# A change to a kernel

A Trainium2 kernel in raw Bass. Each change is traced through the code before it is run; then its result is given, and at the end why.

## The inputs

From the reference program:

~~~python
D_MODEL = 1024
BATCH = 1
SEQ = 128
DEPTH = 1
DEC_BATCH = 1
DEC_SEQ = 512
PAST_LEN = 128
GRID_W = 64
CONV_DIM = 512
CONV_WIDTH = 31
NA_HEADS = 8
HEAD_DIM = 64
NA_DIM = NA_HEADS * HEAD_DIM
NA_KH = 8
NA_KW = 16
NA_QB = 16
NA_KB = NA_QB + NA_KW
NA_NCB = GRID_W // NA_QB
FNET_GROUPS = 4
FNET_DIM = 512
FNET_GROUP_DIM = FNET_DIM // FNET_GROUPS
N_BRANCHES = 3
IN_DIM = 2 * CONV_DIM + 3 * NA_DIM + FNET_DIM + N_BRANCHES * D_MODEL
SPLITS = (2 * CONV_DIM, 2 * CONV_DIM + NA_DIM, 2 * CONV_DIM + 2 * NA_DIM, 2 * CONV_DIM + 3 * NA_DIM, 2 * CONV_DIM + 3 * NA_DIM + FNET_DIM)
N_EXPERTS = 16
CAPACITY_FACTOR = 2
D_EXPERT = 1024
CTX_Q_BLOCK = 128
EPS = 1e-6
NEG_INF = -1e30
kernel_name = 'hybrid_diffusion_trunk_step'
_drawn_inputs = setup_inputs
def setup_inputs(seed: int = 0) -> dict:
    key = jax.random.key(seed)
    ks = jax.random.split(key, 26)
    D = D_MODEL
    return {
        'x_prompt': _normal(ks[0], (BATCH, SEQ, D), 1.0),
        'x_sample': _normal(ks[1], (DEC_BATCH, DEC_SEQ, D), 1.0),
        'cache_k': _normal(ks[2], (DEC_BATCH, DEPTH, PAST_LEN, NA_HEADS, HEAD_DIM), 1.0),
        'cache_v': _normal(ks[3], (DEC_BATCH, DEPTH, PAST_LEN, NA_HEADS, HEAD_DIM), 1.0),
        'c': _normal(ks[4], (DEC_BATCH, D), 1.0),
        'c_ctx': _normal(ks[5], (D,), 1.0),
        'w_ada': _normal(ks[6], (DEPTH, D, 6 * D), 0.5 * D ** -0.5),
        'b_ada': _normal(ks[7], (DEPTH, 6 * D), 0.02),
        'norm1_g': 1.0 + _normal(ks[8], (DEPTH, D), 0.05),
        'w_in': _normal(ks[9], (DEPTH, D, IN_DIM), D ** -0.5),
        'conv_w': _normal(ks[10], (DEPTH, CONV_WIDTH, CONV_DIM), CONV_WIDTH ** -0.5),
        'conv_b': _normal(ks[11], (DEPTH, CONV_DIM), 0.02),
        'conv_ln_g': 1.0 + _normal(ks[12], (DEPTH, CONV_DIM), 0.05),
        'conv_ln_b': _normal(ks[13], (DEPTH, CONV_DIM), 0.02),
        'w_conv_out': _normal(ks[14], (DEPTH, CONV_DIM, D), CONV_DIM ** -0.5),
        'rpb': _normal(ks[15], (DEPTH, NA_HEADS, 2 * NA_KH - 1, 2 * NA_KW - 1), 0.1),
        'w_na_out': _normal(ks[16], (DEPTH, NA_DIM, D), NA_DIM ** -0.5),
        'w_fnet': _normal(ks[17], (DEPTH, FNET_DIM, D), FNET_DIM ** -0.5),
        'w_out': _normal(ks[18], (DEPTH, D, D), D ** -0.5),
        'norm2_g': 1.0 + _normal(ks[19], (DEPTH, D), 0.05),
        'w_router': _normal(ks[20], (DEPTH, D, N_EXPERTS), D ** -0.5),
        'b_router': _normal(ks[21], (DEPTH, N_EXPERTS), 0.01),
        'w_e_gate': _normal(ks[22], (DEPTH, N_EXPERTS, D, D_EXPERT), D ** -0.5),
        'w_e_up': _normal(ks[23], (DEPTH, N_EXPERTS, D, D_EXPERT), D ** -0.5),
        'w_e_down': _normal(ks[24], (DEPTH, N_EXPERTS, D_EXPERT, D), D_EXPERT ** -0.5),
        'final_norm_g': 1.0 + _normal(ks[25], (D,), 0.05),
    }
def setup_inputs(seed=0):
    import zlib
    import numpy as np
    out = dict(_drawn_inputs(seed))
    spreads = {}
    factors = {'cache_k': 5.701,
     'cache_v': 4.771,
     'conv_b': 8.0,
     'conv_ln_g': 8.0,
     'conv_ln_b': 8.0,
     'rpb': 64.0,
     'norm2_g': 5.252,
     'b_router': 8.0}
    for name, (base, spread) in spreads.items():
        noise = np.random.default_rng([zlib.crc32(name.encode()), seed]).standard_normal(out[name].shape)
        drawn = base * np.exp(spread * noise) if base else spread * noise
        out[name] = __import__('jax').numpy.asarray(drawn.astype(out[name].dtype))
    for name, factor in factors.items():
        out[name] = (out[name] * factor).astype(out[name].dtype)
    return out
~~~

## The kernel

This version passes the check below. Parts that the changes do not touch are left out, as marked.

~~~python
from contextlib import ExitStack
import numpy as np
import concourse.bass as bass
from concourse import mybir
F32 = mybir.dt.float32
F32R = mybir.dt.float32r
U32 = mybir.dt.uint32
ALU = mybir.AluOpType
ACT = mybir.ActivationFunctionType
AX = mybir.AxisListType.X
P = 128
D = 1024
DC = D // P
NP, NS = 128, 512
T = NP + NS
TT = T // P
TH = T // 2
H, DH = 8, 64
GW = 64
# ... lines 20 to 24 left out
E_N = 16
FE = 1024
CAP_S, CAP_P = 2 * NS // E_N, 2 * NP // E_N
M_E = CAP_S + CAP_P
EPS = 1e-6
UN = 2048
SCALE = DH ** -0.5
BW = 48
RPL = 32 + 120 * BW
# ... lines 34 to 36 left out
Y_N = Y_S + NS
# ... lines 38 to 64 left out
TILE_ORDER = [1, 2, 3, 4, 0]
JOBS += [("out", u, t) for u in range(4) for t in TILE_ORDER]
IN_JOBS = [("u2", 0), ("q", 4), ("k", 6), ("v", 8), ("f", 10), ("g0", 12), ("g1", 16), ("g2", 20)]
J_OF = {j: n for n, j in enumerate(JOBS)}
BY_DVE = ("f", "uv", "fnet", "na", "conv", "out")
# ... lines 70 to 83 stand in the diff
KB = [0, 8, 24, 32]
VARIANT = [0, 1, 1, 2]
U_OFF = [16, 8, 8, 0]
def trunk(nc, a, outs, consts, scratch):
    y_prompt, y_sample, new_k, new_v = outs
# ... lines 89 to 107 left out
    with ExitStack() as ctx:
        def sem(name):
            return ctx.enter_context(nc.semaphore(name))
        def place(stack, name, shape, dt=F32):
            return stack.enter_context(nc.sbuf_tensor(name, shape, dt))
        ident = place(ctx, "ident", [P, P])
# ... lines 114 to 125 left out
        idxT = place(ctx, "idxT", [M_E, E_N], U32)
        gateT = place(ctx, "gateT", [M_E, E_N])
        idx_g = place(ctx, "idx_g", [M_E, 1], U32)
        idx_s = place(ctx, "idx_s", [M_E, 1], U32)
        with ExitStack() as p1:
            wring = place(p1, "wring", [P, 2, UN])
            hring = place(p1, "hring", [P, 2, UN], F32R)
            lring = place(p1, "lring", [P, 2, UN], F32R)
# ... lines 134 to 138 left out
            with ExitStack() as t1:
                vw = place(t1, "vw", [P, 2, 2, 512])
                bm = place(t1, "bm", [P, 2, 8, 32])
                sp = place(t1, "sp", [P, 2, 384])
# ... lines 143 to 149 left out
            with ExitStack() as t3:
                place(t3, "before", [P, 2560])
                h3 = place(t3, "h3", [P, UN], F32R)
                l3 = place(t3, "l3", [P, UN], F32R)
            fa = place(p1, "fa", [P, 17648])
        X = xg_f[:, :].rearrange("p (t d) -> p t d", t=TT)
        G = xg_f[:, :].rearrange("p (b t) -> p b t", b=DC)
# ... lines 157 to 160 left out
        K = fa[:, 5120:7680].rearrange("p (c t) -> p c t", c=CB)
        Bt = fa[:, 7680:10752].rearrange("p (h r u) -> p h r u", h=H, r=8)
        M = fa[:, 5120:10240].rearrange("p (b t) -> p b t", b=DC)
        U = fa[:, 10752:10752 + CB * U_N].rearrange("p (c t) -> p c t", c=CB)
        Y = fa[:, 13492:13492 + CB * Y_N].rearrange("p (c t) -> p c t", c=CB)
# ... lines 166 to 171 left out
        modall = xg_f[0:2, 0:4 * D]
        bias24 = fa[0:24, 1600:1856]
        pick24 = fa[0:24, 1856:1904].rearrange("p (u g) -> p u g", g=2)
        c2 = fa[0:2, 13492:13492 + D]
# ... lines 176 to 186 left out
        X2 = fa[:, 0:TT * D].rearrange("p (t d) -> p t d", t=TT)
# ... lines 188 to 196 left out
        br = fa[0:1, SM + 1168:SM + 1184]
        lgs = fa[:, SM + 960:SM + 1040].rearrange("p (t e) -> p t e", t=TT)
        aff = fa[:, SM + 880:SM + 960].rearrange("p (t e) -> p t e", t=TT)
        affT = fa[0:E_N, SM:SM + T]
        vals = fa[0:E_N, SM + 640:SM + 720]
# ... lines 202 to 216 stand in the diff
        fgbc = fa[:, 10752:11776]
        bank = [ctx.enter_context(nc.psum_tensor(f"bank{i}", [P, 512], F32)) for i in range(8)]
        def job_bank(n):
            return bank[n % 2][:, :], bank[2 + n % 2][:, 0:P]
        def job_halves(n):
            return (slice(0, TH), bank[n % 2][:, 0:TH]), (slice(TH, T), bank[2 + n % 2][:, 0:TH])
        s_cst = sem("s_cst"); s_x = sem("s_x"); s_cast = sem("s_cast")
        s_rpad = sem("s_rpad"); s_rpb1 = sem("s_rpb1"); s_rpb2 = sem("s_rpb2"); s_bt = sem("s_bt")
        s_w = [sem(f"s_w{i}") for i in range(5)]
        s_hi = sem("s_hi"); s_lov = sem("s_lov"); s_lop = sem("s_lop")
        s_job = sem("s_job"); s_ja = sem("s_ja"); s_jd = sem("s_jd")
        s_turn = sem("s_turn"); s_turned = sem("s_turned"); s_c4 = sem("s_c4")
        s_ada = sem("s_ada"); s_rows4 = sem("s_rows4"); s_mrow = sem("s_mrow"); s_modrow = sem("s_modrow")
        s_mcol = sem("s_mcol"); s_modcol = sem("s_modcol"); s_modst = sem("s_modst")
        s_ssq = sem("s_ssq"); s_rstd = sem("s_rstd"); s_xhat = sem("s_xhat")
        s_a1 = sem("s_a1"); s_hh = sem("s_hh"); s_h = sem("s_h")
        s_tb = sem("s_tb"); s_u = sem("s_u"); s_fh = sem("s_fh"); s_uvh = sem("s_uvh")
        s_cv = sem("s_cv"); s_vst = sem("s_vst"); s_vw = [sem("s_vwa"), sem("s_vwb")]
        s_kt = sem("s_kt"); s_ko = sem("s_ko"); s_out = sem("s_out")
        s_sc = sem("s_sc"); s_bm = sem("s_bm"); s_ev = sem("s_ev"); s_mx = sem("s_mx"); s_ex = sem("s_ex")
        s_pn = sem("s_pn"); s_pt = sem("s_pt"); s_pte = sem("s_pte"); s_pv = sem("s_pv"); s_at = sem("s_at")
        s_bh = sem("s_bh"); s_bl = sem("s_bl")
        s_ln = sem("s_ln"); s_lnd = sem("s_lnd"); s_lnc = sem("s_lnc"); s_lns = sem("s_lns"); s_lnr = sem("s_lnr"); s_yc = sem("s_yc"); s_ysq = sem("s_ysq")
        s_yr = sem("s_yr"); s_yt = sem("s_yt"); s_yz = sem("s_yz")
        s_bc = sem("s_bc"); s_x2 = sem("s_x2"); s_xr = sem("s_xr")
        s_q2 = sem("s_q2"); s_r2 = sem("s_r2"); s_h2 = sem("s_h2"); s_hst = [sem("s_hsta"), sem("s_hstb")]; s_xst = sem("s_xst")
# ... lines 243 to 252 stand in the diff
        def at(e):
            return slice(e, e + 1) if isinstance(e, int) else bass.ds(e, 1)
        block = ctx.enter_context(nc.Block())
        def by_block(x):
            return x.rearrange("p (n r i) -> p r n i", n=4, r=ROWS)
        EARLY = U_OF[("ada", 23)] + 1
        raw_slots = [wring[:, 0, :], wring[:, 1, :], fa[:, 8704:8704 + UN], fa[:, 6656:6656 + UN], fa[:, 13492:13492 + UN]]
# ... lines 260 to 268 left out
        def unit_used(eng, u):
# ... lines 270 to 273 left out
            last = {"in": ("in", i), "dft": ("z", 3), "out": ("out", i, 0)}.get(kind, (kind, 4 * i + 3))
            if kind == "in":
                name, first = [(n, f) for n, f in IN_JOBS if f <= i][-1]
                last = (name, i - first, TT - 1) if name == "v" else (name, 2 * (i - first) + 1)
            eng.wait_ge(s_job, J_OF[last] + 1)
# ... lines 279 to 284 left out
        def _(sp):
            def unit(u):
                earlier = [v for v in range(u) if SLOT[v] == SLOT[u]]
                if earlier:
                    lo_ready(sp, earlier[-1])
                elif SLOT[u] == 4:
                    sp.wait_ge(s_turn, 1)
                sp.dma_start(unit_view(raw(u), u), unit_src(u)).then_inc(s_w[SLOT[u]], 16)
            unit(0)
            for dst, src in ((ident[:, :], consts["ident"]), (c2[0:1, :], a["c_ctx"].rearrange("(o d) -> o d", o=1)),
                             (c2[1:2, :], a["c"]), (cwr, a["conv_w"][0]),
                             (kraw, a["cache_k"][0, 0].rearrange("l h d -> l (h d)"))):
                sp.dma_start(dst, src).then_inc(s_cst, 16)
            for r0, src in ((0, a["norm1_g"][0]), (8, a["conv_b"][0]), (12, a["conv_ln_g"][0]), (16, a["conv_ln_b"][0])):
                n = src.shape[0] // P
                sp.dma_start(rows20[r0:r0 + n, :], src.rearrange("(c p) -> c p", p=P)).then_inc(s_cst, 16)
            for dst, src in ((ones[:, :], consts["ones"]), (sel4[:, :], consts["sel4"]), (bias24, a["b_ada"].rearrange("o (u n) -> (o u) n", n=256)),
                             (pick24, consts["pick"]),
                             (graw, consts["dft_g"]), (mask[:, :, :], consts["mask"])):
                sp.dma_start(dst, src).then_inc(s_cst, 16)
            for u in range(1, 5):
                unit(u)
            sp.dma_start(X[:, 0, :], a["x_prompt"][0]).then_inc(s_x, 16)
            for t in range(4):
                sp.dma_start(X[:, 1 + t, :], a["x_sample"][0, t * P:(t + 1) * P, :]).then_inc(s_x, 16)
            sp.dma_start(vc, a["cache_v"][0, 0].rearrange("l h d -> l (h d)")).then_inc(s_x, 16)
# ... lines 311 to 326 stand in the diff
            gp.memset(half[:, :], -0.5).then_inc(s_pa, 1)
            gp.wait_ge(s_rpad, 1)
            gp.dma_start(rpb_d[:, 0:32], rpad[0:16, 0:32]).then_inc(s_rpb1, 16)
            gp.wait_ge(s_rpb1, 16)
            gp.dma_start(rpad[:, 0:31], a["rpb"][0].rearrange("h a b -> (h a) b")).then_inc(s_rpb1, 16)
# ... lines 332 to 335 left out
            gp.tensor_scalar(stat[:, 5:10], stat[:, 0:5], 1.0 / D, EPS, ALU.mult, ALU.add).then_inc(s_pa, 1)
            gp.wait_ge(s_pa, 2)
            gp.tensor_tensor(stat[:, 10:15], stat[:, 5:10], half[:, 0:5], ALU.pow).then_inc(s_rstd, 1)
            def lo(u):
                gp.wait_ge(s_hi, u + 1)
                gp.tensor_tensor(split(u)[1], raw(u), split(u)[0].bitcast(F32),
                                 ALU.subtract).then_inc(s_lop, 1)
# ... lines 343 to 348 left out
            for r in range(8):
                src = bass.AP(rpb_d.tensor, 16 + (7 - r) * BW - 1, [[RPL, 16], [15 * BW, H], [1, 8 * BW]])
                gp.dma_start(Bt[16 * r:16 * r + 16].rearrange("p h r u -> p h (r u)"), src).then_inc(s_bt, 16)
# ... lines 352 to 373 left out
            gp.tensor_tensor(stat[:, 25:30], stat[:, 20:25], half[:, 0:5], ALU.pow).then_inc(s_lnr, 1)
            for u in rest[ln:]:
                lo(u)
            for i, t in enumerate(TILE_ORDER):
                gp.wait_ge(s_q2, i + 1)
# ... lines 379 to 387 stand in the diff
            def step():
                gp.tensor_tensor(half[0:1, 7:8], half[0:1, 5:6], half[0:1, 6:7], ALU.add)
            def gather(e):
                gp.tensor_copy(idx_g[:, :], idxT[:, at(e)]).then_inc(e_col, 1)
                gp.wait_ge(e_col, e + 1)
# ... lines 393 to 403 stand in the diff
                gp.wait_ge(e_y, 2 * e + 2)
# ... lines 405 to 414 stand in the diff
                gp.wait_ge(s_pa, 8 + t)
                gp.tensor_tensor(stat[:, 10 + t:11 + t], stat[:, 5 + t:6 + t], half[:, 0:1], ALU.pow).then_inc(s_fr, 1)
        @block.scalar
        def _(act):
            def hi(u):
# ... lines 420 to 423 left out
                act.copy(split(u)[0], raw(u)).then_inc(s_hi, 1)
            def take(n, out, func=ACT.Copy, scale=1.0):
                act.wait_ge(s_job, n + 1)
                for t, b in job_halves(n):
                    ins = act.activation(out[:, t], b, func, scale=scale)
                return ins
# ... lines 430 to 433 left out
            act.copy(c4[:, :, 0:2], cs3.rearrange("p (c g) -> p c g", g=2)).then_inc(s_c4, 1)
            act.copy(gtab_h[:, :], graw).then_inc(s_c4, 1)
# ... lines 436 to 438 left out
            for t in range(TT):
                act.activation(tmp5[:, 0:2, :].rearrange("p a b -> p (a b)")[:, 0:D], X[:, t, :], ACT.Square,
# ... lines 441 to 445 left out
            for dc in range(DC):
                n = J_OF[("xT", dc)]
                act.wait_ge(s_job, n + 1)
                if dc >= 4:
                    act.wait_ge(s_h, dc - 3)
                bs, bp = job_bank(n)
                o = tmp5[:, dc % 4, :]
                act.activation(o[:, NP:T], bs, ACT.Identity, bias=modcol[:, dc, 1:2], scale=A1[:, dc, 1:2])
                act.activation(o[:, 0:NP], bp, ACT.Identity, bias=modcol[:, dc, 0:1], scale=A1[:, dc, 0:1]).then_inc(s_ja, 1)
                act.wait_ge(s_ja, dc + 1)
                act.copy(hTh[:, dc, :], o).then_inc(s_hh, 1)
            act.wait_ge(s_u0, 1)
            for i in range(4):
                first = U_OF[("in", i)]
                for b in (2 * i, 2 * i + 1):
                    n = J_OF[("u2", b)]
                    if b < 4:
                        act.wait_ge(s_job, n + 1)
                        (_, b0), (_, b1) = job_halves(n)
                        act.copy(U[:, b, U_P:U_P + NP], b0[:, 0:NP])
                        act.copy(U[:, b, U_S:U_S + TH - NP], b0[:, NP:TH])
                        act.copy(U[:, b, U_S + TH - NP:U_S + NS], b1).then_inc(s_ja, 1)
# ... lines 468 to 477 left out
            for i in range(4):
# ... lines 479 to 482 left out
                for t, b in job_halves(n):
                    ins = act.copy(bh[:, i, t], b)
                ins.then_inc(s_fh, 1)
            def uv_hi(g):
                for t in range(TT):
                    n = J_OF[("uv", g, t)]
                    act.wait_ge(s_job, n + 1)
                    act.copy(uvh[:, g % 2, t, :], bank[n % 2][:, 0:256]).then_inc(s_uvh, 1)
# ... lines 491 to 529 left out
            def window_values(blk):
                for c in range(2):
                    src = bass.AP(v_d.tensor, (4 * c * GW + KB[blk]) * 512, [[GW * 512, 4], [512, 32], [1, 512]])
# ... lines 533 to 590 left out
            for c in range(CB):
                act.copy(bh[:, c, 0:NP], Q[:, c, 0:NP])
                act.copy(bh[:, c, NP:T].rearrange("p (r n i) -> p r n i", r=ROWS, n=4), by_block(Q[:, c, NP:T])).then_inc(s_bh, 1)
# ... lines 594 to 605 left out
            for c in range(CB):
                act.wait_ge(s_yz, c + 1)
                act.copy(bh[:, c, :], Yc[:, c, :]).then_inc(s_bh, 1)
# ... lines 609 to 613 left out
            for g in range(2):
                act.dma_start(g1bc[:, g, :], mods_d[g:g + 1, 0:D].to_broadcast([P, D])).then_inc(s_bc, 16)
                act.dma_start(sh2bc[:, g, :], mods_d[g:g + 1, D:2 * D].to_broadcast([P, D])).then_inc(s_bc, 16)
            act.dma_start(n2bc, a["norm2_g"].to_broadcast([P, D])).then_inc(s_bc, 16)
# ... lines 618 to 620 left out
            for b in range(DC - 1):
                act.wait_ge(s_gm, DC + b + 1)
                act.copy(hTh[:, b, :], M[:, b, :]).then_inc(s_hh, 1)
            act.wait_ge(s_job, J_OF[("conv", 7)] + 1)
            act.wait_ge(s_gm, 2 * DC)
            act.copy(hTh[:, DC - 1, :], M[:, DC - 1, :]).then_inc(s_hh, 1)
            hi(u + 3)
            for g in range(2):
                act.dma_start(A2bc[:, g, :], mods_d[g:g + 1, 2 * D:3 * D].to_broadcast([P, D])).then_inc(s_bc2, 16)
            act.dma_start(wr, a["w_router"][0].rearrange("(c p) e -> p c e", p=P)).then_inc(s_bc2, 16)
            act.dma_start(br, a["b_router"]).then_inc(s_bc2, 16)
# ... lines 632 to 638 left out
            def turned(i):
                for hf in range(2):
# ... lines 641 to 643 left out
                    act.copy(h2T[:, i % 2, 4 * hf:4 * hf + 4, :],
                             bank[4 + hf][:, :].rearrange("p (c t) -> p c t", c=4)).then_inc(s_t2e, 1)
            for i in range(TT + 1):
# ... lines 647 to 651 left out
                if i >= 1:
                    t = TILE_ORDER[i - 1]
                    act.wait_ge(s_h2, i)
# ... lines 655 to 657 left out
                if i >= 2:
                    softmax_exp(i - 2)
            act.wait_ge(s_hst[0], 48)
            act.wait_ge(s_hst[1], 32)
            act.wait_ge(s_xst, 16 * TT)
# ... lines 663 to 713 stand in the diff
            for t in range(TT):
                act.wait_ge(s_fin[t], 16)
                act.activation(junk, fin[:, t, :], ACT.Square, accum_out=stat[:, t:t + 1]).then_inc(s_fq, 1)
                act.wait_ge(s_fq, t + 1)
            for t in range(TT):
# ... lines 719 to 723 left out
        def _(dve):
            n_va = [0]
            def link(ins):
                n_va[0] += 1
                ins.then_inc(s_va, 1)
                dve.wait_ge(s_va, n_va[0])
            def lo(u):
                dve.wait_ge(s_hi, u + 1)
                dve.tensor_tensor(split(u)[1], raw(u), split(u)[0].bitcast(F32),
                                  ALU.subtract).then_inc(s_lov, 1)
            taps = [(k, c) for k in range(CW) for c in range(CB)]
            tap = [0]
            def conv(n):
                for _ in range(n):
# ... lines 738 to 740 left out
                    if k == 0:
                        ins = dve.tensor_scalar(Y[:, c, :], U[:, c, 0:Y_N], cwT[:, c, 0:1], None, ALU.mult)
                    else:
                        dve.wait_ge(s_cv, tap[0] - CB + 1)
                        ins = dve.scalar_tensor_tensor(Y[:, c, :], U[:, c, k:k + Y_N], cwT[:, c, k:k + 1], Y[:, c, :],
                                                       ALU.mult, ALU.add)
                    ins.then_inc(s_cv, 1)
# ... lines 748 to 770 left out
            dve.tensor_scalar(cs3, cs3, 0.5, None, ALU.mult).then_inc(s_cast, 1)
            dve.wait_ge(s_c4, 1)
            dve.wait_ge(s_cast, 1)
            dve.tensor_tensor(c4[:, :, 2:4], cs3.rearrange("p (c g) -> p c g", g=2), c4[:, :, 0:2].bitcast(F32),
                              ALU.subtract).then_inc(s_cast, 1)
            lo(0); lo(1)
            dve.wait_ge(s_c4, 2)
            dve.tensor_tensor(gtab_l[:, :], graw, gtab_h[:, :].bitcast(F32), ALU.subtract).then_inc(s_cast, 1)
            dve.tensor_scalar(hlnb[:, 0:8], colsT[:, 12:20], 0.5, None, ALU.mult).then_inc(s_cast, 1)
            for i in range(8):
                ada_rows(i)
                if i == 6:
                    dve.wait_ge(s_rstd, 1)
                    for t in range(TT):
                        dve.tensor_scalar(X[:, t, :], X[:, t, :], stat[:, 10 + t:11 + t], None, ALU.mult).then_inc(s_xhat, 1)
# ... lines 786 to 795 left out
            dve.scalar_tensor_tensor(A1[:, :, :], modcol[:, DC:2 * DC, :], 1.0,
                                     colsT[:, 0:DC].unsqueeze(2).to_broadcast([P, DC, 2]), ALU.add, ALU.mult).then_inc(s_a1, 1)
# ... lines 798 to 800 left out
            for i in range(4):
                first = U_OF[("in", i)]
                base = 8 + 4 * i
                for j in range(4):
                    lo(first + 1 + j)
                    if j == 0 and i >= 2:
                        for b in (2 * i - 4, 2 * i - 3):
                            dve.wait_ge(s_ja, freed(J_OF[("u2", b + 4)])[1])
                            for lo_, n_, x0 in ((U_P, NP, 0), (U_S, NS, NP)):
                                ins = dve.scalar_tensor_tensor(U[:, b, lo_:lo_ + n_], tmp5[:, b % 2, x0:x0 + n_], 1.0,
# ... lines 811 to 822 left out
            for i in range(4):
# ... lines 824 to 826 left out
                for t, b in job_halves(n):
                    ins = dve.tensor_tensor(bl[:, i, t], b, bh[:, i, t].bitcast(F32), ALU.subtract)
# ... lines 829 to 882 left out
            def product(kind, b):
# ... lines 884 to 888 left out
                for t, bk in job_halves(n):
                    ins = dve.scalar_tensor_tensor(dst[:, b, t], G[:, b, t], 1.0, bk, ALU.add, ALU.mult)
# ... lines 891 to 901 left out
            for t in range(TT):
                ins = dve.tensor_scalar(diag[:, t * P:(t + 1) * P], ident[:, :], stat[:, 15 + t:16 + t], None, ALU.mult)
# ... lines 904 to 911 left out
            for t in range(TT):
                ins = dve.tensor_scalar(diag[:, t * P:(t + 1) * P], ident[:, :], stat[:, 25 + t:26 + t], None, ALU.mult)
# ... lines 914 to 918 left out
            for c in range(CB):
# ... lines 920 to 922 left out
                dve.tensor_tensor(bl[:, c, NP:T].rearrange(tok, r=ROWS, n=4), by_block(Q[:, c, NP:T]),
                                  bh[:, c, NP:T].rearrange(tok, r=ROWS, n=4).bitcast(F32), ALU.subtract).then_inc(s_bl, 1)
            for c in range(CB):
                dve.wait_ge(s_yt, c + 1)
                dve.scalar_tensor_tensor(Yc[:, c, :], Yq[:, c, :], 1.0, Yc[:, c, :], ALU.add, ALU.mult).then_inc(s_yz, 1)
# ... lines 928 to 935 left out
            for b in range(DC):
                product("conv", b)
                dve.wait_ge(s_jd, n0 + b + 1)
                dve.scalar_tensor_tensor(M[:, b, :], G[:, b, :], 0.5, M[:, b, :], ALU.mult, ALU.add).then_inc(s_gm, 1)
                if b >= 1:
                    dve.wait_ge(s_hh, DC + b)
                    dve.tensor_tensor(hTl[:, b - 1, :], M[:, b - 1, :], hTh[:, b - 1, :].bitcast(F32), ALU.subtract).then_inc(s_h, 1)
            dve.wait_ge(s_hh, 2 * DC)
            dve.tensor_tensor(hTl[:, DC - 1, :], M[:, DC - 1, :], hTh[:, DC - 1, :].bitcast(F32), ALU.subtract).then_inc(s_h, 1)
            def residual(i, t):
                n = J_OF[("out", i, t)]
                g = 0 if t == 0 else 1
                cols = slice(256 * i, 256 * i + 256)
                dve.wait_ge(s_job, n + 1)
                dve.scalar_tensor_tensor(otmp[:, n % 2, :], bank[n % 2][:, 0:256], 0.5, g1bc[:, g, cols], ALU.mult,
                                         ALU.mult).then_inc(s_jd, 1)
                dve.wait_ge(s_jd, freed(n)[1])
                ins = dve.tensor_tensor(X2[:, t, cols], X2[:, t, cols], otmp[:, n % 2, :], ALU.add)
                ins.then_inc(s_x2 if i == 3 else s_xp, 1)
            def norm2(i):
# ... lines 956 to 961 left out
                link(dve.scalar_tensor_tensor(h2t[:, i % 2, :], X2[:, t, :], stat[:, 10 + t:11 + t], A2bc[:, g, :],
                                              ALU.mult, ALU.mult))
                dve.tensor_tensor(h2t[:, i % 2, :], h2t[:, i % 2, :], sh2bc[:, g, :], ALU.add).then_inc(s_h2, 1)
            def softmax(i):
                t = TILE_ORDER[i]
                dve.wait_ge(s_lg, i + 1)
                dve.tensor_copy(lgs[:, i, :], bank[7][:, 0:E_N]).then_inc(s_lgc, 1)
# ... lines 969 to 973 left out
                dve.tensor_scalar(aff[:, t, :], aff[:, t, :], stat[:, 46 + i:47 + i], None, ALU.mult).then_inc(s_aff, 1)
# ... lines 975 to 979 left out
            dve.wait_ge(s_bc2, 16 * 4)
            for g in range(2):
                dve.scalar_tensor_tensor(A2bc[:, g, :], A2bc[:, g, :], 1.0, n2bc, ALU.add, ALU.mult).then_inc(s_a2, 1)
# ... lines 983 to 991 left out
            def top(x0, x1, v0, cap):
                for r in range(cap // 8):
                    v = slice(v0 + 8 * r, v0 + 8 * r + 8)
# ... lines 995 to 998 left out
            link(dve.tensor_copy(affT[:, NP:T], bank[6][0:E_N, :]))
# ... lines 1000 to 1002 left out
            link(dve.tensor_copy(affT[:, 0:NP], bank[3][0:E_N, 0:P]))
            top(0, NP, CAP_S, CAP_P)
            dve.tensor_scalar(idxf[:, 0:CAP_S], idxu[:, 0:CAP_S], float(NP), None, ALU.add)
            dve.tensor_copy(idxf[:, CAP_S:M_E], idxu[:, CAP_S:M_E]).then_inc(s_idx, 1)
            dve.wait_ge(s_idxp, 1)
            dve.tensor_copy(idxT[:, :], bank[4][0:M_E, 0:E_N]).then_inc(s_route, 1)
# ... lines 1009 to 1066 stand in the diff
                dve.scalar_tensor_tensor(fin[:, t, :], fin[:, t, :], stat[:, 10 + t:11 + t], fgbc, ALU.mult,
                                         ALU.mult).then_inc(s_fy, 1)
        @block.tensor
        def _(pe):
            def mm3(out, lh, ll, rh, rl, start, stop):
                pe.matmul(out, lh, rh, start=start, stop=False)
                pe.matmul(out, lh, rl, start=False, stop=False)
                return pe.matmul(out, ll, rh, start=False, stop=stop)
# ... lines 1075 to 1080 left out
            def block_steps(n, u, c0, xh, xl, nk, wait_h=False):
                wh, wl = slot(u)
                (t0, b0), (t1, b1) = job_halves(n)
                for c in range(nk):
# ... lines 1085 to 1088 left out
                    a_h, a_l = wh[:, c, c0:c0 + P], wl[:, c, c0:c0 + P]
# ... lines 1090 to 1095 left out
                    last = pe.matmul(b1, a_l, xh[:, c, t1], start=False, stop=en)
                    if en:
                        last.then_inc(s_job, 1)
                    yield last
# ... lines 1100 to 1106 left out
            for dc in range(DC):
                pe.transpose(bank[7][:, 2 * dc:2 * dc + 2], c2[:, dc * P:(dc + 1) * P], ident[0:2, 0:2])
            pe.transpose(bank[7][:, 16:36], rows20, ident[0:20, 0:20])
            for c in range(CB):
                pe.transpose(bank[7][:, 64 + CW * c:64 + CW * (c + 1)], cwr[:, c * P:(c + 1) * P], ident[0:CW, 0:CW])
            for c in range(CB):
                last = pe.transpose(bank[6][:, c * P:(c + 1) * P], kraw[:, c * P:(c + 1) * P], ident[:, :])
            last.then_inc(s_turn, 1)
            def ada(i):
# ... lines 1116 to 1119 left out
                wh, wl = slot(u)
                for dc in range(DC):
                    pe.matmul(bank[4 + i % 2][:, 0:256], c4[:, dc, :], wh[:, dc, :], start=dc == 0, stop=False)
                    last = pe.matmul(bank[4 + i % 2][:, 0:256], c4[:, dc, :], wl[:, dc, :], start=False, stop=dc == DC - 1)
                last.then_inc(s_ada, 1)
# ... lines 1125 to 1131 left out
            def ada_turn(i):
# ... lines 1133 to 1135 left out
                for j in range(2):
                    last = pe.transpose(bank[6][:, 2 * j:2 * j + 2], modrow[:, i % 2, j * P:(j + 1) * P], ident[0:2, 0:2])
                last.then_inc(s_mcol, 1)
# ... lines 1139 to 1206 left out
            def token_major(kind, i, t, u):
                n = J_OF[(kind, i, t)]
                bank_free(n)
                wh, wl = slot(u)
                x = slice(t * P, (t + 1) * P)
                for dc in range(DC):
                    if kind == "out" and i == 0 and t == TILE_ORDER[0]:
                        pe.wait_ge(s_h, DC + dc + 1)
                    last = mm3(bank[n % 2][:, 0:256], hTh[:, dc, x], hTl[:, dc, x], wh[:, dc, :], wl[:, dc, :], dc == 0,
# ... lines 1216 to 1223 left out
            for c in range(4):
                last = pe.transpose(bank[6][:, c * P:(c + 1) * P], K[:, c, 0:NP], ident[:, :])
# ... lines 1226 to 1233 left out
            for it in range(len(ITEMS) + 2):
# ... lines 1235 to 1252 left out
                if 1 <= it <= len(ITEMS):
# ... lines 1254 to 1258 left out
                    for c in range(1 if blk < 0 else 3):
                        last = pe.transpose(bank[6][:, c * P:(c + 1) * P], sp[:, j % 2, c * P:(c + 1) * P], ident[:, :])
                    last.then_inc(s_pt, 1)
                if it >= 2:
# ... lines 1263 to 1270 left out
                    cols = slice(DH * h, DH * h + DH)
                    vals_ = [vp[:, cols]] if blk < 0 else [vw[:, blk % 2, 0, cols], vw[:, blk % 2, 1, cols], vc[:, cols]]
                    for c, v in enumerate(vals_):
                        last = pe.matmul(out, v, pT[:, j % 2, c * P:(c + 1) * P], start=c == 0, stop=c == len(vals_) - 1)
# ... lines 1275 to 1288 left out
            def ln_sums(src, col):
                for t in range(TT):
                    for c in range(CB):
                        last = pe.matmul(bank[7][:, col + t:col + t + 1], src[:, c, t * P:(t + 1) * P], ones[:, 0:1],
                                         start=c == 0, stop=c == CB - 1)
                last.then_inc(s_ln, 1)
# ... lines 1295 to 1320 left out
            def turn2(i):
                pe.wait_ge(s_h2, i + 1)
                if i >= 1:
                    pe.wait_ge(s_t2e, 2 * i)
                for hf in range(2):
                    for c in range(4):
                        dc = 4 * hf + c
                        last = pe.transpose(bank[4 + hf][:, c * P:(c + 1) * P], h2t[:, i % 2, dc * P:(dc + 1) * P], ident[:, :])
                    last.then_inc(s_t2, 1)
            def route(i):
                pe.wait_ge(s_t2e, 2 * i + 2)
                pe.wait_ge(s_bc2, 16 * 4)
                if i >= 1:
                    pe.wait_ge(s_lgc, i)
                out = bank[7][:, 0:E_N]
                for dc in range(DC):
                    pe.matmul(out, h2T[:, i % 2, dc, :], wr[:, dc, :], start=dc == 0, stop=False)
                pe.matmul(out, ones[0:1, :], br, start=False, stop=True).then_inc(s_lg, 1)
            def turn_aff(i):
                t = TILE_ORDER[i]
                pe.wait_ge(s_aff, i + 1)
                dst = bank[3][0:E_N, 0:P] if t == 0 else bank[6][0:E_N, (t - 1) * P:t * P]
                pe.transpose(dst, aff[:, t, :], ident[:, :]).then_inc(s_affp, 1)
# ... lines 1344 to 1355 left out
            pe.wait_ge(s_idx, 1)
            pe.transpose(bank[4][0:M_E, 0:E_N], idxf, ident[0:E_N, 0:E_N])
            pe.transpose(bank[4][0:M_E, E_N:2 * E_N], vals, ident[0:E_N, 0:E_N]).then_inc(s_idxp, 1)
            def turn_tokens(e):
                pe.wait_ge(e_x, 16 * e + 16)
# ... lines 1361 to 1419 stand in the diff
_OUTS = [(1, NP, D), (1, NS, D), (1, 1, NP, H, DH), (1, 1, NP, H, DH)]
_SCRATCH = [("mods", (2, 4 * D)), ("rpbpad", (16, RPL)), ("vals", (NS, 512)), ("h2", (T, D)), ("acc", (T, D))]
def shape_constants():
    p = np.arange(P)
    ang = 2 * np.pi * np.outer(p, p) / P
# ... lines 1425 to 1438 left out
    made = {"pick": pick, "ident": np.eye(P), "ones": np.ones((P, P)), "dft_g": dft_g, "dft_l": dft_l, "mask": mask, "sel4": sel4}
    return {k: np.ascontiguousarray(v, dtype=np.float32) for k, v in made.items()}
def kernel(**inputs):
# ... lines 1442 to 1445 left out
    for name in _INS:
        x = np.ascontiguousarray(inputs[name])
        arrays["in_" + name] = x
        a[name] = nc.dram_tensor("in_" + name, x.shape, F32, kind="ExternalInput").ap()
    consts = {}
    for name, x in shape_constants().items():
        arrays["const_" + name] = x
        consts[name] = nc.dram_tensor("const_" + name, x.shape, F32, kind="ExternalInput").ap()
# ... lines 1454 to 1458 left out
~~~

## The check

Each version is built for the chip and then run in the instruction-level simulator with its race detector on. The run must end, and the outputs must be finite and agree with the reference within bounds. A version can fail by a data race, a semaphore race, a deadlock, NaN or inf, wrong values, a read of memory that it has not written, or a refusal by the build. The simulator fills memory that was never written with NaN and refuses most reads of bytes that still belong to an earlier tile.

## Change 1, to the kernel above

~~~diff
--- before.py
+++ after.py
@@ -70,14 +70,11 @@
 def freed(n):
     dve = JOBS[n][0] in BY_DVE
     return dve, sum((JOBS[i][0] in BY_DVE) == dve for i in range(n + 1))
-EXPERT_UNITS = [("w_e_gate", 0, 0), ("w_e_gate", 0, 1), ("w_e_up", 0, 0), ("w_e_up", 0, 1),
-                ("w_e_gate", 1, 0), ("w_e_gate", 1, 1), ("w_e_up", 1, 0), ("w_e_up", 1, 1)]
-EXPERT_UNITS += [("w_e_down", None, q) for q in range(4)]
-def expert_unit(k):
-    name, ch, r = EXPERT_UNITS[k]
-    if ch is None:
-        return name, slice(256 * r, 256 * r + 256), slice(0, D)
-    return name, slice(512 * r, 512 * r + 512), slice(512 * ch, 512 * ch + 512)
+EXPERT_UNITS = [("w_e_gate", r) for r in range(4)] + [("w_e_up", r) for r in range(4)]
+EXPERT_UNITS += [("w_e_down", r) for r in range(4)]
+N_E = len(EXPERT_UNITS)
+RING = 16
+EARLY_SLOTS = 13
 ITEMS = [(-1, h) for h in range(H)] + [(n, h) for n in range(4) for h in range(H)]
 def gate_step(it):
     return DC * (DC - 1) * it // len(ITEMS)
@@ -202,15 +199,11 @@
         idxf = fa[0:E_N, SM + 720:SM + 800]
         idxu = fa[0:E_N, SM + 800:SM + 880].bitcast(U32)
         with ExitStack() as p2:
-            w2 = place(p2, "w2", [P, 12, UN])
-            h2r = place(p2, "h2r", [P, 3, UN], F32R)
-            l2r = place(p2, "l2r", [P, 3, UN], F32R)
+            w2 = place(p2, "w2", [P, RING, UN])
             xe = place(p2, "xe", [M_E, D])
-            xTh = place(p2, "xTh", [P, DC, M_E], F32R)
-            xTl = place(p2, "xTl", [P, DC, M_E], F32R)
-            sg = place(p2, "sg", [M_E, D])
-            hTh2 = place(p2, "hTh2", [P, DC, M_E], F32R)
-            hTl2 = place(p2, "hTl2", [P, DC, M_E], F32R)
+            xT2 = place(p2, "xT2", [P, DC, M_E])
+            hT2 = place(p2, "hT2", [P, DC, M_E])
+            yT2 = place(p2, "yT2", [P, DC, M_E])
             ye = place(p2, "ye", [M_E, D])
             g2r = place(p2, "g2r", [M_E, D])
         fin = xg_f[:, :].rearrange("p (t d) -> p t d", t=TT)
@@ -243,10 +236,10 @@
         s_t2 = sem("s_t2"); s_t2e = sem("s_t2e"); s_lg = sem("s_lg"); s_lgc = sem("s_lgc"); s_mx2 = sem("s_mx2"); s_ex2 = sem("s_ex2")
         s_aff = sem("s_aff"); s_affp = sem("s_affp"); s_idx = sem("s_idx"); s_idxp = sem("s_idxp")
         s_route = sem("s_route"); s_va = sem("s_va"); s_gm = sem("s_gm"); s_a2 = sem("s_a2"); s_xp = sem("s_xp"); s_u0 = sem("s_u0"); s_aa = sem("s_aa"); s_pa = sem("s_pa")
-        e_w = [sem(f"e_w{i}") for i in range(12)]; s_bc2 = sem("s_bc2")
-        e_hi = sem("e_hi"); e_lo = sem("e_lo"); e_unit = sem("e_unit")
-        e_col = sem("e_col"); e_x = sem("e_x"); e_xt = sem("e_xt"); e_xh = sem("e_xh"); e_xl = sem("e_xl")
-        e_sg = sem("e_sg"); e_h = sem("e_h"); e_ht = sem("e_ht"); e_hh = sem("e_hh"); e_hl = sem("e_hl")
+        e_w = [sem(f"e_w{i}") for i in range(RING)]; s_bc2 = sem("s_bc2")
+        e_unit = sem("e_unit"); e_up = sem("e_up"); e_down = sem("e_down")
+        e_col = sem("e_col"); e_x = sem("e_x"); e_xt = sem("e_xt"); e_xh = sem("e_xh")
+        e_sg = sem("e_sg"); e_h = sem("e_h"); e_yt = sem("e_yt"); e_yb = sem("e_yb")
         e_y = sem("e_y"); e_cs = sem("e_cs"); e_add = sem("e_add"); s_g2 = sem("s_g2")
         s_fin = [sem(f"s_fin{i}") for i in range(TT)]; s_fg = sem("s_fg"); s_fq = sem("s_fq"); s_fr = sem("s_fr"); s_fy = sem("s_fy")
         N_CST = 15
@@ -311,16 +304,18 @@
             for u in range(5, N_U):
                 unit(u)
             unit_used(sp, N_U - 1)
-            def expert(e):
-                for k in range(12):
-                    name, rows, cols = expert_unit(k)
-                    src = a[name][0, at(e), rows, cols].rearrange("o (c p) n -> p (o c) n", p=P)
-                    if not (isinstance(e, int) and e == 0):
-                        sp.wait_ge(e_lo, 12 * e + (k - 11))
-                    sp.dma_start(w2[:, k, :].rearrange("p (c n) -> p c n", n=src.shape[2]), src).then_inc(e_w[k], 16)
-            expert(0)
-            with sp.Fori(1, E_N) as e:
-                expert(e)
+            for n in range(N_E * E_N):
+                e, (name, r) = n // N_E, EXPERT_UNITS[n % N_E]
+                src = a[name][0, e, 256 * r:256 * r + 256, :]
+                if n == EARLY_SLOTS:
+                    sp.wait_ge(s_h2, TT)
+                if n >= RING:
+                    sp.wait_ge(e_unit, n - RING + 1)
+                if name == "w_e_down":
+                    sp.dma_start(w2[:, n % RING, :].rearrange("p (c n) -> p c n", c=2),
+                                 src.rearrange("(c p) n -> p c n", p=P)).then_inc(e_w[n % RING], 16)
+                else:
+                    sp.dma_start(w2[:, n % RING, :], src.rearrange("(p c) n -> p (c n)", c=2)).then_inc(e_w[n % RING], 16)
         @block.gpsimd
         def _(gp):
             gp.memset(rpad, 0.0).then_inc(s_rpad, 1)
@@ -379,9 +374,6 @@
                 gp.tensor_scalar(stat[:, 5 + t:6 + t], stat[:, t:t + 1], 1.0 / D, EPS, ALU.mult, ALU.add).then_inc(s_pa, 1)
                 gp.wait_ge(s_pa, 3 + i)
                 gp.tensor_tensor(stat[:, 10 + t:11 + t], stat[:, 5 + t:6 + t], half[:, 0:1], ALU.pow).then_inc(s_r2, 1)
-            for k in range(3):
-                gp.wait_ge(e_hi, k + 1)
-                gp.tensor_tensor(l2r[:, k, :], w2[:, k, :], h2r[:, k, :].bitcast(F32), ALU.subtract).then_inc(e_lo, 1)
             gp.wait_ge(s_route, 2)
             for st in (s_hst[0], s_hst[1], s_xst):
                 gp.wait_ge(st, 16 * {id(s_hst[0]): 3, id(s_hst[1]): 2}.get(id(st), 5))
@@ -393,11 +385,11 @@
                 step()
                 gp.indirect_dma_start(xe[:, :], None, h2_d, bass.IndirectOffsetOnAxis(idx_g[:, 0:1], 0)).then_inc(e_x, 16)
             gather(0)
-            def expert(e, last):
-                if not last:
+            for e in range(E_N):
+                if e < E_N - 1:
                     gp.wait_ge(e_xt, 2 * e + 2)
                     gather(e + 1)
-                if not (isinstance(e, int) and e == 0):
+                if e >= 1:
                     gp.wait_ge(e_add, 16 * e)
                 gp.tensor_copy(idx_s[:, :], idxT[:, at(e)]).then_inc(e_cs, 1)
                 gp.wait_ge(e_cs, e + 1)
@@ -405,10 +397,6 @@
                 step()
                 gp.indirect_dma_start(acc_d, bass.IndirectOffsetOnAxis(idx_s[:, 0:1], 0), ye[:, :], None,
                                       compute_op=ALU.add).then_inc(e_add, 16)
-            expert(0, False)
-            with gp.Fori(1, E_N - 1) as e:
-                expert(e, False)
-            expert(E_N - 1, True)
             for t in range(TT):
                 gp.wait_ge(s_fq, t + 1)
                 gp.tensor_scalar(stat[:, 5 + t:6 + t], stat[:, t:t + 1], 1.0 / D, EPS, ALU.mult, ALU.add).then_inc(s_pa, 1)
@@ -663,51 +651,31 @@
             act.dma_start(fgbc, a["final_norm_g"].rearrange("(o d) -> o d", o=1).to_broadcast([P, D])).then_inc(s_fg, 16)
             act.dma_start(g2r[0:CAP_S, :], mods_d[1:2, 3 * D:4 * D].to_broadcast([CAP_S, D])).then_inc(s_g2, 16)
             act.dma_start(g2r[CAP_S:M_E, :], mods_d[0:1, 3 * D:4 * D].to_broadcast([CAP_P, D])).then_inc(s_g2, 16)
-            def e_hi_unit(e, k):
-                act.wait_ge(e_w[k], 16 * e + 16)
-                if not (isinstance(e, int) and e == 0 and k < 3):
-                    act.wait_ge(e_unit, 12 * e + (k - 2))
-                act.copy(h2r[:, k % 3, :], w2[:, k, :]).then_inc(e_hi, 1)
-            def x_hi(n):
+            def x_out(n):
                 for hf in range(2):
                     act.wait_ge(e_xt, 2 * n + (hf + 1))
-                    act.copy(xTh[:, 4 * hf:4 * hf + 4, :],
+                    act.copy(xT2[:, 4 * hf:4 * hf + 4, :],
                              bank[6 + hf][:, 0:4 * M_E].rearrange("p (c t) -> p c t", c=4)).then_inc(e_xh, 1)
-            def silu(e, hf):
-                act.wait_ge(e_unit, 12 * e + (4 * hf + 2))
-                if not (isinstance(e, int) and e == 0) and hf == 0:
-                    act.wait_ge(e_ht, 2 * e)
-                act.activation(sg[:, 512 * hf:512 * hf + 512], bank[hf][0:M_E, :], ACT.Silu).then_inc(e_sg, 1)
-            def h_hi(e, hf):
-                act.wait_ge(e_ht, 2 * e + (hf + 1))
-                act.copy(hTh2[:, 4 * hf:4 * hf + 4, :],
-                         bank[hf][:, 0:4 * M_E].rearrange("p (c t) -> p c t", c=4)).then_inc(e_hh, 1)
-            def expert(e, last):
-                e_hi_unit(e, 4)
-                silu(e, 0)
-                for k in (5, 6, 7):
-                    e_hi_unit(e, k)
-                h_hi(e, 0)
-                e_hi_unit(e, 8)
-                silu(e, 1)
-                e_hi_unit(e, 9)
-                e_hi_unit(e, 10)
-                h_hi(e, 1)
-                e_hi_unit(e, 11)
-                if not last:
-                    e_hi_unit(e + 1, 0)
-                    x_hi(e + 1)
-                    for k in (1, 2, 3):
-                        e_hi_unit(e + 1, k)
-            for k in range(3):
-                e_hi_unit(0, k)
+            def silu(e):
+                act.wait_ge(e_unit, N_E * e + 4)
+                for hf in range(2):
+                    act.activation(hT2[:, 4 * hf:4 * hf + 4, :], bank[hf][:, 0:4 * M_E].rearrange("p (c t) -> p c t", c=4),
+                                   ACT.Silu).then_inc(e_sg, 1)
+            def y_out(e):
+                for hf in range(2):
+                    if hf == 0:
+                        act.wait_ge(e_down, e + 1)
+                    else:
+                        act.wait_ge(e_unit, N_E * e + N_E)
+                    act.copy(yT2[:, 4 * hf:4 * hf + 4, :],
+                             bank[4 + hf][:, 0:4 * M_E].rearrange("p (c t) -> p c t", c=4)).then_inc(e_yt, 1)
             softmax_exp(TT - 1)
-            x_hi(0)
-            e_hi_unit(0, 3)
-            expert(0, False)
-            with act.Fori(1, E_N - 1) as e:
-                expert(e, False)
-            expert(E_N - 1, True)
+            x_out(0)
+            for e in range(E_N):
+                silu(e)
+                if e < E_N - 1:
+                    x_out(e + 1)
+                y_out(e)
             act.wait_ge(e_add, 16 * E_N)
             for t in range(TT):
                 act.dma_start(fin[:, t, :], acc_d[t * P:(t + 1) * P, :]).then_inc(s_fin[t], 16)
@@ -1009,58 +977,27 @@
             dve.tensor_copy(gateT[:, :], bank[4][0:M_E, E_N:2 * E_N]).then_inc(s_route, 1)
             dve.wait_ge(s_route, 2)
             dve.wait_ge(s_g2, 32)
-            def e_lo_unit(e, k):
-                dve.wait_ge(e_hi, 12 * e + (k + 1))
-                dve.tensor_tensor(l2r[:, k % 3, :], w2[:, k, :], h2r[:, k % 3, :].bitcast(F32),
-                                  ALU.subtract).then_inc(e_lo, 1)
-            def x_lo(e):
+            def gated(e):
                 for hf in range(2):
-                    dve.wait_ge(e_xh, 2 * e + (hf + 1))
-                    dve.tensor_tensor(xTl[:, 4 * hf:4 * hf + 4, :], bank[6 + hf][:, 0:4 * M_E].rearrange("p (c t) -> p c t", c=4),
-                                      xTh[:, 4 * hf:4 * hf + 4, :].bitcast(F32), ALU.subtract).then_inc(e_xl, 1)
-            def gated(e, hf):
-                dve.wait_ge(e_unit, 12 * e + (4 * hf + 4))
-                dve.wait_ge(e_sg, 2 * e + (hf + 1))
-                x = sg[:, 512 * hf:512 * hf + 512]
-                dve.tensor_tensor(x, x, bank[2 + hf][0:M_E, :], ALU.mult).then_inc(e_h, 1)
-            def h_lo(e, hf):
-                dve.wait_ge(e_hh, 2 * e + (hf + 1))
-                dve.tensor_tensor(hTl2[:, 4 * hf:4 * hf + 4, :], bank[hf][:, 0:4 * M_E].rearrange("p (c t) -> p c t", c=4),
-                                  hTh2[:, 4 * hf:4 * hf + 4, :].bitcast(F32), ALU.subtract).then_inc(e_hl, 1)
-            def expert(e, last):
-                e_lo_unit(e, 4)
-                e_lo_unit(e, 5)
-                gated(e, 0)
-                e_lo_unit(e, 6)
-                e_lo_unit(e, 7)
-                h_lo(e, 0)
-                e_lo_unit(e, 8)
-                e_lo_unit(e, 9)
-                gated(e, 1)
-                e_lo_unit(e, 10)
-                h_lo(e, 1)
-                e_lo_unit(e, 11)
-                if not last:
-                    e_lo_unit(e + 1, 0)
-                    x_lo(e + 1)
-                    e_lo_unit(e + 1, 1)
-                    e_lo_unit(e + 1, 2)
-                dve.wait_ge(e_unit, 12 * e + 12)
-                if not (isinstance(e, int) and e == 0):
+                    if hf == 0:
+                        dve.wait_ge(e_up, e + 1)
+                    else:
+                        dve.wait_ge(e_unit, N_E * e + 8)
+                    dve.wait_ge(e_sg, 2 * e + (hf + 1))
+                    x = hT2[:, 4 * hf:4 * hf + 4, :]
+                    dve.tensor_tensor(x, x, bank[2 + hf][:, 0:4 * M_E].rearrange("p (c t) -> p c t", c=4),
+                                      ALU.mult).then_inc(e_h, 1)
+            def weigh(e):
+                if e >= 1:
                     dve.wait_ge(e_add, 16 * e)
                 for hf in range(2):
+                    dve.wait_ge(e_yb, 2 * e + (hf + 1))
                     x = slice(512 * hf, 512 * hf + 512)
-                    dve.scalar_tensor_tensor(ye[:, x], bank[4 + hf][0:M_E, :], gateT[:, at(e)], g2r[:, x], ALU.mult,
+                    dve.scalar_tensor_tensor(ye[:, x], bank[2 + hf][0:M_E, :], gateT[:, at(e)], g2r[:, x], ALU.mult,
                                              ALU.mult).then_inc(e_y, 1)
-                if not last:
-                    e_lo_unit(e + 1, 3)
-            x_lo(0)
-            dve.wait_ge(e_lo, 3)
-            e_lo_unit(0, 3)
-            expert(0, False)
-            with dve.Fori(1, E_N - 1) as e:
-                expert(e, False)
-            expert(E_N - 1, True)
+            for e in range(E_N):
+                gated(e)
+                weigh(e)
             dve.wait_ge(s_fg, 16)
             for t in range(TT):
                 dve.wait_ge(s_fr, t + 1)
@@ -1361,59 +1298,50 @@
                 for hf in range(2):
                     for c in range(4):
                         dc = 4 * hf + c
-                        last = pe.transpose(bank[6 + hf][:, c * M_E:(c + 1) * M_E], xe[:, dc * P:(dc + 1) * P],
-                                            ident[0:M_E, 0:M_E])
+                        rows = slice(256 * (dc // 2) + dc % 2, 256 * (dc // 2) + 256, 2)
+                        last = pe.transpose(bank[6 + hf][:, c * M_E:(c + 1) * M_E], xe[:, rows], ident[0:M_E, 0:M_E])
                     last.then_inc(e_xt, 1)
-            def gate_up(e, k):
-                name, ch, r = EXPERT_UNITS[k]
-                pe.wait_ge(e_lo, 12 * e + (k + 1))
-                wh = h2r[:, k % 3, :].rearrange("p (c n) -> p c n", c=4)
-                wl = l2r[:, k % 3, :].rearrange("p (c n) -> p c n", c=4)
-                out = bank[(0 if name == "w_e_gate" else 2) + ch][0:M_E, :]
-                for c in range(4):
-                    last = mm3(out, xTh[:, 4 * r + c, :], xTl[:, 4 * r + c, :], wh[:, c, :], wl[:, c, :],
-                               r == 0 and c == 0, r == 1 and c == 3)
+            def expert_unit(e, k):
+                n = N_E * e + k
+                r = k % 4
+                pe.wait_ge(e_w[n % RING], 16 * (n // RING + 1))
+                w = w2[:, n % RING, :].rearrange("p (c n) -> p c n", c=2)
+                x = hT2 if k >= 8 else xT2
+                for j in range(DC):
+                    out = bank[2 * (k // 4) + j // 4][:, M_E * (j % 4):M_E * (j % 4) + M_E]
+                    for c in range(2):
+                        last = pe.matmul(out, w[:, c, j * P:(j + 1) * P], x[:, 2 * r + c, :], start=r == 0 and c == 0 and j % 4 == 0,
+                                         stop=r == 3 and c == 1 and j % 4 == 3)
+                    if j == 3 and k == 7:
+                        last.then_inc(e_up, 1)
+                    if j == 3 and k == 11:
+                        last.then_inc(e_down, 1)
                 last.then_inc(e_unit, 1)
-            def down(e, k):
-                pe.wait_ge(e_lo, 12 * e + (k + 1))
-                wh = h2r[:, k % 3, :].rearrange("p (c n) -> p c n", c=2)
-                wl = l2r[:, k % 3, :].rearrange("p (c n) -> p c n", c=2)
-                q = k - 8
-                for c in range(2):
-                    for hf in range(2):
-                        n = slice(512 * hf, 512 * hf + 512)
-                        last = mm3(bank[4 + hf][0:M_E, :], hTh2[:, 2 * q + c, :], hTl2[:, 2 * q + c, :], wh[:, c, n],
-                                   wl[:, c, n], q == 0 and c == 0, q == 3 and c == 1)
-                last.then_inc(e_unit, 1)
-            def turn_h(e, hf):
-                pe.wait_ge(e_h, 2 * e + (hf + 1))
-                for c in range(4):
-                    fc = 4 * hf + c
-                    ins = pe.transpose(bank[hf][:, c * M_E:(c + 1) * M_E], sg[:, fc * P:(fc + 1) * P], ident[0:M_E, 0:M_E])
-                ins.then_inc(e_ht, 1)
-            def expert(e, last):
-                pe.wait_ge(e_xl, 2 * e + 2)
-                for k in range(5):
-                    gate_up(e, k)
-                turn_h(e, 0)
-                for k in range(5, 8):
-                    gate_up(e, k)
-                if not (isinstance(e, int) and e == 0):
+            def turn_back(e):
+                for hf in range(2):
+                    pe.wait_ge(e_yt, 2 * e + (hf + 1))
+                    for c in range(4):
+                        last = pe.transpose(bank[2 + hf][0:M_E, c * P:(c + 1) * P], yT2[:, 4 * hf + c, :], ident[:, :])
+                    last.then_inc(e_yb, 1)
+            turn_tokens(0)
+            for e in range(E_N):
+                pe.wait_ge(e_xh, 2 * e + 2)
+                expert_unit(e, 0)
+                if e >= 1:
+                    turn_back(e - 1)
+                for k in range(1, 4):
+                    expert_unit(e, k)
+                if e >= 1:
                     pe.wait_ge(e_y, 2 * e)
-                pe.wait_ge(e_hl, 2 * e + 1)
-                down(e, 8)
-                turn_h(e, 1)
-                down(e, 9)
-                if not last:
+                for k in range(4, 8):
+                    expert_unit(e, k)
+                if e < E_N - 1:
                     turn_tokens(e + 1)
-                pe.wait_ge(e_hl, 2 * e + 2)
-                down(e, 10)
-                down(e, 11)
-            turn_tokens(0)
-            expert(0, False)
-            with pe.Fori(1, E_N - 1) as e:
-                expert(e, False)
-            expert(E_N - 1, True)
+                for k in range(8, 12):
+                    if k % 2 == 0:
+                        pe.wait_ge(e_h, 2 * e + (k - 6) // 2)
+                    expert_unit(e, k)
+            turn_back(E_N - 1)
 _INS = ["x_prompt", "x_sample", "cache_k", "cache_v", "c", "c_ctx", "w_ada", "b_ada", "norm1_g", "w_in", "conv_w", "conv_b",
         "conv_ln_g", "conv_ln_b", "w_conv_out", "rpb", "w_na_out", "w_fnet", "w_out", "norm2_g", "w_router", "b_router",
         "w_e_gate", "w_e_up", "w_e_down", "final_norm_g"]
~~~

### Trace

1. The hunks in order.
 - Constants: `EXPERT_UNITS` becomes 4 gate, 4 up and 4 down units of 256 rows; `RING = 16`, `EARLY_SLOTS = 13`.
 - SBUF: `w2` grows to 16 slots; `h2r`, `l2r`, `xTh`, `xTl`, `sg`, `hTh2`, `hTl2` go; `xT2`, `hT2`, `yT2` come.
 - Semaphores: 16 `e_w`; `e_up`, `e_down`, `e_yt`, `e_yb` are new; the hi/lo ones go.
 - SP: an unrolled loop of 192 loads gated by `s_h2` and `e_unit`.
 - GpSimd: three `lo` subtractions go; the loop is unrolled.
 - ACT: `x_out`, `silu`, `y_out`. DVE: `gated`, `weigh`.
 - PE: strided `turn_tokens`, fp32 `expert_unit` with weights stationary, `turn_back` into banks 2 and 3.

2. Layout in floats from the start of the p2 area. Old: 24576 + 6144 + 6144 = 36864, `xe` to 37888, `xTh`/`xTl` to 39168, `sg` to 40192, `hTh2`/`hTl2` to 41472, `ye` to 42496, `g2r` to 43520. New: `w2` to 32768, `xe` to 33792, three of 640 to 35712, `ye` to 36736, `g2r` to 37760. The area shrinks, so space is not at issue.

3. Could the new layout hit `fgbc = fa[:, 10752:11776]`, loaded before the experts and read at the end? In the passing version nothing up to 43520 may cover it, so under stack placement `fa` starts at or after 32768. The new end, 37760, is then at most `fa` column 4992. That lies inside `X2` (columns 0 to 5119), which ACT sees stored by `act.wait_ge(s_xst, 16 * TT)` before `g2r` is loaded; GpSimd waits for the same store before the gather, and DVE waits `s_g2`. No conflict with `fgbc`.

4. Are slots 12 to 15 dead when SP fills them? Slots 0 to 11 keep their old offsets and old gate, `unit_used(sp, N_U - 1)`. Slot 12 covers 24576 to 26624 under the same gate; slots 13 to 15 cover 26624 to 32768 after `sp.wait_ge(s_h2, TT)`. `s_h2` rises once per `norm2`, so 5 means all are done. The tensors at those offsets are mostly declared in lines left out (134 to 138 and 143 to 149); no printed line shows a live reader there. This remains the unproven place.

5. Do the contraction rows agree? Gate load `(p c) n -> p (c n)` puts row 256r + 2p + c at partition p. `turn_tokens` for dc = 2r + c takes columns 256r + c, step 2, 128 of them. dc = 0 gives 0, 2, ..., 254; dc = 5 gives 513, ..., 767; dc = 7 gives 769, ..., 1023. Unit r reads `xT2[:, 2 * r + c, :]`, so they match. Down uses `(c p)`: row 256r + 128c + p, matching feature block j = 2r + c of `hT2`, filled from output columns j·128 onwards.

6. Shapes: a stationary [128,128] and moving [128,80] give [128,80]. Four blocks take 320 of 512 columns. `turn_back` turns [128,80] into [80,128], four blocks fill 512 columns, and `weigh` reads `[0:M_E, :]` with per-token `gateT` and `g2r`. Both matmul operands are fp32 in SBUF; DVE takes only one PSUM input per instruction.

7. Does a single `start` per bank lose a sum? In unit r = 0, j = 0, c = 0 clears the bank. j = 1, c = 0 has start False, finds clear bits and overwrites; c = 1 adds. j = 4 does the same for the next bank. Units r = 1 to 3 only add. The Trainium skill's PSUM page states that `first_mm` clears the whole 2 KiB bank on the written quadrants, and lists this idiom for disjoint columns. Stale bits from `turn_back` in banks 2 and 3 are cleared at k = 4, j = 0 and 4, over all 128 partitions.

8. Weight ring. n = 16 reuses slot 0 after `e_unit >= 1`; PE then waits `16 * (16 // 16 + 1)` = 32. n = 100, slot 4, waits `e_unit >= 85`, that is unit 84, which used slot 4; PE waits 112. n = 191, slot 15, waits 176 and PE waits 192. Each load is ordered after its predecessor's reader, and one load per semaphore is in flight.

9. Banks 0 and 1: unit 0 of expert e overwrites what `silu(e - 1)` read. PE waited `e_h >= 2e` at k = 10 of the previous expert, and `gated` waits `e_sg` first. Closed.

10. Banks 2 and 3: `gated(e, hf=0)` starts on `e_up`, raised at k = 7, j = 3, when bank 2 is complete and PE has moved to bank 3. Half 1 waits `e_unit >= 12e + 8`. `turn_back(e - 1)` comes after `e_h >= 2e`, so it does not meet `gated(e - 1)`. Then `pe.wait_ge(e_y, 2 * e)` holds k = 4 until both `weigh(e - 1)` reads end. For e = 1 these values are 2 and 2; for e = 15, 30 and 30.

11. Banks 4 and 5: `y_out` half 0 waits `e_down`, raised on the last bank-4 matmul; half 1 waits 12e + 12. Down of expert e follows `turn_back(e - 1)`, which waited `e_yt >= 2e`. Banks 6 and 7: `turn_tokens(e + 1)` follows `e_xh >= 2e + 2`.

12. SBUF reuse. `x_out(e + 1)` overwrites `xT2` after `e_xt`, issued after unit 7; the skill states that MATMULs complete in program order, so the readers have ended. `silu(e)` overwrites `hT2` after `e_unit >= 12e + 4`, past the last down. `y_out(e)` overwrites `yT2` after `e_down`, past `turn_back(e - 1)`. `weigh` waits `e_add >= 16e` before writing `ye`. k = 8 and 9 read `hT2` blocks 0 to 3 after `e_h` 2e + 1; k = 10 and 11 wait for 2e + 2.

13. Is there a circular wait? In expert e, PE needs `gather(e + 1)`. GpSimd issues it after scatter e - 1, which needs `e_y >= 2e`, fed by `turn_back(e - 1)` already issued after unit 0. ACT does `silu(e)`, then `x_out(e + 1)`, then `y_out(e)`; PE issues up, `turn_tokens(e + 1)`, then down, in the order ACT needs. DVE's `weigh(e)` needs `turn_back(e)` after unit 0 of e + 1, which needs only `e_xh`. For e = 15, the final `turn_back(E_N - 1)` supplies `e_yb` 31 and 32. No cycle.

14. Removed waits: `dve.wait_ge(e_lo, 3)` guarded only the shared subtractions. Later `s_pa` counts on GpSimd are untouched, since the removed operations raised `e_lo`. No removed name survives in printed code.

15. Weighing: arithmetic, ring, banks and waits all close. The riskiest new access is the early fill of slots 12 to 15; its closing line for 13 to 15 is `sp.wait_ge(s_h2, TT)`, with the tensors beneath unprinted. The forecast is a pass, with that overlap as the remaining risk.

Verdict before the run: it passes the check (chance of passing: 79 in 100).

### Result

The version passed the check. It also gave the right result on a Trainium2 chip.

## Why change 1 passed

A near version failed with a data race:

~~~text
RaceCondition: Single-core race (core 0)
WRITE(w2) without proper synchronization with prior op READ(xg_f) which is DVE instruction #686, but this WRITE is only synchronized with DVE instructions through #680. The current op is SDMA packets on HWDGE queue of SP (qSPDynamicHW) engines 0,1,2,3,4,5,6,7,8,9,10,11,12,13,14,15 (#95 on engine 0).
[cut]
~~~

From that version to this one:

~~~diff
--- before.py
+++ after.py
@@ -75,4 +75,5 @@
 N_E = len(EXPERT_UNITS)
 RING = 16
+EARLY_SLOTS = 13
 ITEMS = [(-1, h) for h in range(H)] + [(n, h) for n in range(4) for h in range(H)]
 def gate_step(it):
@@ -307,4 +308,6 @@
                 e, (name, r) = n // N_E, EXPERT_UNITS[n % N_E]
                 src = a[name][0, e, 256 * r:256 * r + 256, :]
+                if n == EARLY_SLOTS:
+                    sp.wait_ge(s_h2, TT)
                 if n >= RING:
                     sp.wait_ge(e_unit, n - RING + 1)
@@ -1308,6 +1311,6 @@
                     out = bank[2 * (k // 4) + j // 4][:, M_E * (j % 4):M_E * (j % 4) + M_E]
                     for c in range(2):
-                        last = pe.matmul(out, w[:, c, j * P:(j + 1) * P], x[:, 2 * r + c, :], start=r == 0 and c == 0,
-                                         stop=r == 3 and c == 1)
+                        last = pe.matmul(out, w[:, c, j * P:(j + 1) * P], x[:, 2 * r + c, :], start=r == 0 and c == 0 and j % 4 == 0,
+                                         stop=r == 3 and c == 1 and j % 4 == 3)
                     if j == 3 and k == 7:
                         last.then_inc(e_up, 1)
~~~

The weak place is the longer weight ring. SP fills slots early, while DVE is still finishing norm2. Slots 13 to 15 are held back by `if n == EARLY_SLOTS:` and `sp.wait_ge(s_h2, TT)`. `s_h2` rises on the last instruction of each norm2, so a count of 5 puts every earlier-waited DVE step of the five tiles behind SP.

The near version lacks those lines. Its message names a WRITE of `w2` from SP's queue against a READ of `xg_f` by DVE #686, with ordering only through #680. The bytes of `w2` therefore overlap `xg_f`. #686 is likely in the last residual or norm2 work, because the views concerned are in left-out lines. That an unordered overwrite races comes from the message; that `s_h2` orders it comes from the code.

The near version also had `start=r == 0 and c == 0` for every `j`. By the Trainium skill's PSUM page, each such start clears the bits of the whole bank, so unit r = 1 would overwrite the sums of the earlier blocks instead of adding. The added `and j % 4 == 0` leaves one clear per bank. The race stopped that version first, so these wrong values were not run.

The trace in hindsight. The forecast was right. Step 4 decided it by naming `sp.wait_ge(s_h2, TT)`, and step 7 closed the accumulation. Step 13 is false in "which needs only `e_xh`": unit 0 of e + 1 also waits `pe.wait_ge(e_w[n % RING], 16 * (n // RING + 1))`. For n = 12(e + 1), SP's own wait asks at most `e_unit >= 12e - 3`, which is already past, so the conclusion stands. Step 4 rested on left-out declarations, and step 3 on assumed stack placement. The near message supplies the live owner under the ring, `xg_f`, and the pass settles the doubt about slots 12 to 15 for the simulator. The ring, bank and space counts recompute correctly.

To carry over. When a prefetch ring grows over older tensors, check for each added slot that the loader waits for the last reader on every engine, not only for the last matmul. When several column blocks share a PSUM bank on the same quadrants across interleaved accumulations, check that none of their matmuls after the first has `start`.
